# A change to a kernel

A Trainium2 kernel in Tile. Each change is traced through the code before it is run; then its result is given, and at the end why.

## The inputs

From the reference program:

~~~python
D_MODEL = 1024
BATCH = 1
SEQ = 512
DEPTH = 2
CTX_LEN = 256
GRID_W = 64
HEAD_DIM = 64
NA_HEADS = 6
NA_KR = 8
NA_KW = 16
NA_QB = 16
NA_SPAN = NA_QB + NA_KW
SWA_HEADS = 6
SWA_KV_HEADS = 2
SWA_WINDOW = 128
SWA_BLOCK = 128
FNET_GROUPS = 4
FNET_GROUP_DIM = 64
NA_WIDTH = NA_HEADS * HEAD_DIM
SWA_WIDTH = SWA_HEADS * HEAD_DIM
SWA_KV_WIDTH = SWA_KV_HEADS * HEAD_DIM
FNET_WIDTH = FNET_GROUPS * FNET_GROUP_DIM
D_MIX = NA_WIDTH + SWA_WIDTH + FNET_WIDTH
D_IN = 3 * NA_WIDTH + SWA_WIDTH + 2 * SWA_KV_WIDTH + FNET_WIDTH
IN_SPLITS = (NA_WIDTH, 2 * NA_WIDTH, 3 * NA_WIDTH, 3 * NA_WIDTH + SWA_WIDTH,
             3 * NA_WIDTH + SWA_WIDTH + SWA_KV_WIDTH, 3 * NA_WIDTH + SWA_WIDTH + 2 * SWA_KV_WIDTH)
D_FF = 256 * ((8 * D_MODEL // 3 + 255) // 256)
N_SUB = 3
N_MOD = 3 * N_SUB
MACARON_WEIGHT = 0.5
ROPE_BASE = 10000.0
RMS_EPS = 1e-6
NEG_INF = -1e30
kernel_name = 'hybrid_natten_swa_fnet_macaron_dit'
_drawn_inputs = setup_inputs
def setup_inputs(seed: int = 0) -> dict:
    key = jax.random.key(seed)
    ks = jax.random.split(key, 14)
    nrm = jax.random.normal
    f32 = jnp.float32
    return {
        'x': nrm(ks[0], (BATCH, SEQ, D_MODEL), f32),
        'c': nrm(ks[1], (BATCH, D_MODEL), f32),
        'ctx': nrm(ks[2], (BATCH, CTX_LEN, D_MODEL), f32),
        'c_ctx': nrm(ks[3], (D_MODEL,), f32),
        'w_mod': nrm(ks[4], (DEPTH, D_MODEL, N_MOD * D_MODEL), f32) * (0.5 * D_MODEL ** -0.5),
        'b_mod': nrm(ks[5], (DEPTH, N_MOD * D_MODEL), f32) * 0.01,
        'g_pre': 1.0 + 0.01 * nrm(ks[6], (DEPTH, N_SUB, D_MODEL), f32),
        'g_post': 1.0 + 0.01 * nrm(ks[7], (DEPTH, N_SUB, D_MODEL), f32),
        'w_ffn_in': nrm(ks[8], (DEPTH, 2, D_MODEL, 2 * D_FF), f32) * D_MODEL ** -0.5,
        'w_ffn_out': nrm(ks[9], (DEPTH, 2, D_FF, D_MODEL), f32) * D_FF ** -0.5,
        'w_in': nrm(ks[10], (DEPTH, D_MODEL, D_IN), f32) * D_MODEL ** -0.5,
        'w_out': nrm(ks[11], (DEPTH, D_MIX, D_MODEL), f32) * D_MIX ** -0.5,
        'na_rpb': nrm(ks[12], (DEPTH, NA_HEADS, 2 * NA_KR - 1, 2 * NA_KW - 1), f32) * 0.1,
        'swa_sink': nrm(ks[13], (DEPTH, SWA_HEADS), f32) * 0.5,
    }
def setup_inputs(seed=0):
    import zlib
    import numpy as np
    out = dict(_drawn_inputs(seed))
    spreads = {}
    factors = {'b_mod': 2.891, 'g_pre': 8.0, 'g_post': 8.0, 'na_rpb': 8.0, 'swa_sink': 8.0}
    for name, (base, spread) in spreads.items():
        noise = np.random.default_rng([zlib.crc32(name.encode()), seed]).standard_normal(out[name].shape)
        drawn = base * np.exp(spread * noise) if base else spread * noise
        out[name] = __import__('jax').numpy.asarray(drawn.astype(out[name].dtype))
    for name, factor in factors.items():
        out[name] = (out[name] * factor).astype(out[name].dtype)
    return out
~~~

## The kernel

This version passes the check below. Parts that the changes do not touch are left out, as marked.

~~~python
import heapq
from contextlib import ExitStack
import numpy as np
import concourse.bass as bass
import concourse.tile as tile
from concourse import mybir
from concourse.masks import make_identity
F32 = mybir.dt.float32
F32R = mybir.dt.float32r
BF16 = mybir.dt.bfloat16
AF = mybir.ActivationFunctionType
ALU = mybir.AluOpType
PSUM = bass.MemoryType.PSUM
D = 1024
KT = 8
NL = 512
NC = 256
NT = NL + NC
DEPTH = 2
DFF = 2816
NPAIR = DFF // 128
CHUNKS = [3, 3, 3, 3, 3, 3, 4]
# ... lines 23 to 25 left out
NEG = -1e30
NA_ST = [0, 64, 192, 256]
NA_SLOT = [(2, 3), (6, 7), (7, 8), (4, 5)]
# ... lines 29 to 38 left out
WIN_ORDER = ["av0", "aq0", "ak0", "av1", "aq1", "ak1", "av2", "aq2", "ak2", "bv", "bk", "bq0", "bq1", "bq2", "fu0", "fu1"]
class Event:
    def __init__(self):
        self.time, self.val, self.waiters = None, None, []
# ... lines 43 to 48 left out
class Sched:
    LAT = 0.15
    def __init__(self):
        self.busy = {}
# ... lines 53 to 56 left out
    def spawn(self, gen, prio=5):
        th = Thread(gen, prio, self.cur.t if self.cur else 0.0)
        self.alive += 1
        self._advance(th)
    def set(self, ev, val=None):
        ev.time, ev.val = (self.cur.t if self.cur else 0.0), val
        ws, ev.waiters = ev.waiters, []
        for th in ws:
            th.t = max(th.t, ev.time + self.LAT)
            self._advance(th, val)
    def rel(self, name, n=1):
        r = self.res[name]
        r.n += n
        t = self.cur.t if self.cur else 0.0
        while r.waiters:
            r.waiters.sort(key=lambda e: (e[0].prio, e[2]))
            th, k, _ = r.waiters[0]
            if r.n < k:
                break
            r.waiters.pop(0)
            r.n -= k
            th.t = max(th.t, t)
            self._advance(th)
    def _advance(self, th, val=None):
        prev, self.cur = self.cur, th
        try:
            while True:
                y = th.gen.send(val)
                val = None
                if y[0] == "op":
                    th.op = y
                    self.ready.append(th)
                    return
                if y[0] == "wait":
                    ev = y[1]
                    if ev.time is None:
                        ev.waiters.append(th)
# ... lines 94 to 97 left out
                elif y[0] == "acq":
                    r = self.res[y[1]]
                    k = y[2] if len(y) > 2 else 1
                    if r.n < k or any(e[0].prio <= th.prio for e in r.waiters):
                        self.nseq = getattr(self, "nseq", 0) + 1
                        r.waiters.append((th, k, self.nseq))
# ... lines 104 to 109 left out
    def run(self):
        n = 0
        while self.ready:
            best = None
            for th in self.ready:
                e = th.op[1]
                s = max(self.busy.get(e, 0.0), th.t + (0.0 if th.eng == e else self.LAT))
                key = (s, th.prio, n)
                if best is None or key[:2] < best[0][:2]:
                    best = (key, th)
            (s, _, _), th = best
            self.ready.remove(th)
            _, eng, dur, fn = th.op[:4]
            extra = th.op[4] if len(th.op) > 4 else 0.0
            r = fn()
            if LOG is not None:
                LOG.append((getattr(getattr(r, "ins", r), "name", None), eng, s, dur, th.gen.gi_code.co_name if th.gen.gi_yieldfrom is None else th.gen.gi_code.co_name + ">" + th.gen.gi_yieldfrom.gi_code.co_name))
            self.busy[eng] = s + dur
            th.t, th.eng, th.op = s + dur + extra, eng, None
            self._advance(th)
            n += 1
def op(eng, dur, fn, extra=0.0):
    return ("op", eng, dur, fn, extra)
def wait(ev):
    return ("wait", ev)
def acq(name, n=1):
    return ("acq", name, n)
def t_dve(n, ap=False):
    return n / 960.0 + (0.13 if ap else 0.07)
def t_act(n, ap=False):
    return n / 1200.0 + (0.18 if ap else 0.09)
def t_mm(n):
    return n / 2400.0
class Prog:
    def __init__(self, tc, d):
        self.tc, self.nc, self.d = tc, tc.nc, d
        self.S = Sched()
    def setup(self, es):
        tc, nc, d = self.tc, self.nc, self.d
        pool = lambda name, bufs, **k: es.enter_context(tc.tile_pool(name=name, bufs=bufs, **k))
        self.cp = pool("const", 1)
        self.rawp = pool("raw", RAW_W + RAW_M)
        self.wp = pool("w", W_BUFS)
# ... lines 153 to 159 stand in the diff
                     ("pb", 8), ("bias", 2), ("po", 1), ("u", 0), ("v", 0), ("mq", 0)):
            self.S.res[n] = Res(k)
        cp = self.cp
        self.xp = pool("x", 1)
        self.dp = pool("spill", 1, space=bass.MemoryType.DRAM)
        self.spill = self.dp.tile([128, KT * NT], F32, name="spill")
        self.new_x()
        hh = cp.tile([128, KT * NT], F32R, name="hh")
        hl = cp.tile([128, KT * NT], F32R, name="hl")
        y = cp.tile([128, KT * NT], F32, name="y")
        self.all = [t.rearrange("p (k t) -> p k t", k=KT) for t in (hh, hl)]
        self.hh, self.hl = [{"c": t[:, :, :NC], "l": t[:, :, NC:]} for t in self.all]
        self.y = [y[:, i * D : i * D + D] for i in range(6)]
        self.yb = y.rearrange("p (t k e) -> p t k e", t=6, k=KT)
        n = 2 * NT
        self.u = [t[:, :n].rearrange("p (c t) -> p c t", c=2) for t in (hh, hl)]
        self.ab = [t[:, n : n + 6 * NL].rearrange("p (t c e) -> p t c e", t=6, c=2) for t in (hh, hl)]
# ... lines 177 to 184 stand in the diff
        nc.vector.memset(self.nhalf, -0.5)
        self.junk = cp.tile([128, D], BF16, name="junk")
        self.gsd = self.dp.tile([6 * DEPTH, D], F32, name="gsd")
        cs = cp.tile([128, KT, 2], F32, name="cs")
        nc.sync.dma_start(out=cs, in_=d["ccol"])
        self.cs = cp.tile([128, KT, 2], F32, name="cs_act")
        nc.scalar.activation(self.cs, cs, AF.Silu)
        self.sink = cp.tile([128, 12], F32, name="sink")
        self.bmod = cp.tile([128, DEPTH, NMOD], F32, name="bmod")
        self.gpre = cp.tile([128, DEPTH * 24], F32, name="gpre")
        self.gpost = cp.tile([128, DEPTH * 24], F32, name="gpost")
        self.mod = {(l, s): cp.tile([128, NMOD], F32, name=f"mod{l}{s}") for l in range(DEPTH) for s in "cl"}
        for t, n_ in ((self.bmod, "bmod"), (self.gpre, "gpre"), (self.gpost, "gpost"), (self.sink, "sink")):
# ... lines 198 to 200 left out
        self.mod_ev = {(l, c): Event() for l in range(DEPTH) for c in range(9)}
        self.H = {}
        self.gate = {l: Event() for l in range(DEPTH)}
    def new_x(self):
        t = self.xp.tile([128, KT * NT], F32, name="x")
        self.x = [t[:, i * D : i * D + D] for i in range(6)]
    def x_dram(self, t, l, sub):
        if (l, sub) == (0, 0):
            return self.d["ctx"][t * 128 : t * 128 + 128] if t < 2 else self.d["x"][t * 128 - NC : t * 128 - NC + 128]
        return self.spill[:, t * D : t * D + D]
    def bank(self):
        p = self.pb.tile([128, 512], F32, name="b")
        return p
    def items(self):
        d = self.d
        out = []
        def ffn(l, f):
            made = di = 0
            for c in range(len(CHUNKS)):
                need = sum(CHUNKS[: c + 1])
                while made < min(need + 1, NPAIR) or made < K_SKEW:
                    ap = [d["w1"][l, f, 2 * made + h] for h in range(2)]
                    if made < NSTD:
                        out.extend((("w1", l, f, 2 * made + h), [ap[h]]) for h in range(2))
                    else:
                        out.append((("ws", l, f, made), ap))
                    made += 1
                for i in range(CHUNKS[c]):
                    out.append((("w2", l, f, di), [d["w2"][l, f, di]]))
                    di += 1
        for l in range(DEPTH):
            ffn(l, 0)
            out.extend((("win", l, i), [d["win"][l, i]]) for i in range(16))
            out.extend((("dft", l, i), [d["dft"][i]]) for i in range(5 if l == 0 else 4))
            out.extend((("wout", l, i), [d["wout"][l, i]]) for i in range(8))
            ffn(l, 1)
        return out
    def weights(self):
        nc, S = self.nc, self.S
        its = self.items()
        self.W = {}
        for k, _ in its:
# ... lines 243 to 246 left out
        loaded = [[Event() for _ in aps] for _, aps in its]
        def loads():
            yield wait(self.start_w)
            for (key, aps), evs in zip(its, loaded):
                for ap, ev in zip(aps, evs):
                    yield acq("raw_w")
                    raw = self.rawp.tile([128, 1024], F32, name="raw")
                    yield op("sp", 1.45, lambda: nc.sync.dma_start(out=raw, in_=ap), 2.0)
                    S.set(ev, raw)
        def slot():
            wh = self.wp.tile([128, 512], F32R, name="wh")
            wl = self.wp.tile([128, 512], F32R, name="wl")
            return wh, wl
        def block(src, w, ev, after):
            yield op("act", t_act(512), lambda: nc.scalar.activation(w[0], src, AF.Copy))
            S.spawn(low(src, w, ev, after), 0)
        def low(src, w, ev, after):
            yield op("dve", t_dve(512), lambda: nc.vector.tensor_tensor(w[1], src, w[0].bitcast(F32), ALU.subtract))
            after()
            S.set(ev, w)
        def tt(o, a, b, f):
            return op("dve", t_dve(512), lambda: nc.vector.tensor_tensor(o, a, b, f))
        def sums(key, evs):
            rg = yield wait(evs[0])
            left = {0: 4, 1: 2}
            def done(*which):
# ... lines 273 to 308 left out
        def split():
            for (key, _), evs in zip(its, loaded):
                if key[0] == "wout" and key[2] == 0:
                    yield wait(self.gate[key[1]])
                if key[0] != "ws":
                    raw = yield wait(evs[0])
                    for i in range(2):
                        yield acq("w")
                        after = (lambda: S.rel("raw_w")) if i else (lambda: None)
# ... lines 318 to 322 left out
    def tile(self, key):
        w = []
        for ev in self.W[key]:
            h = yield wait(ev)
            w.append(h)
        return w
# ... lines 329 to 332 left out
        nc, S, d = self.nc, self.S, self.d
# ... lines 334 to 355 left out
    def first_mods(self):
        nc, S, d = self.nc, self.S, self.d
        ps = []
        yield acq("pb", 5)
        for _ in range(4):
            p = self.bank()
            ps.append(p)
        pt = self.bank()
# ... lines 364 to 367 left out
                w = [self.wp.tile([128, 512], F32, name=n) for n in ("wh", "wl")]
# ... lines 369 to 425 left out
    def rstd(self, a, b):
# ... lines 427 to 432 left out
        R = self.np.tile([128, 1], F32, name="R")
        yield op("pool", 0.47, lambda: nc.gpsimd.tensor_tensor(R, r, self.nhalf, op=ALU.pow))
        return R
    def rows(self, post, streams):
        nc, S = self.nc, self.S
# ... lines 438 to 448 left out
    def chain(self, gi, src, post, pre, out=False):
        nc, S = self.nc, self.S
        s, lo, hi = self.groups[gi]
        prio = self.prio[s, lo, hi]
        tiles = (2 * gi, 2 * gi + 1)
        ready = [Event(), Event()]
        INV = 1.0 / 32.0
        def one(t):
            y, x = self.y[t], lambda: self.x[t]
            if src is not None:
                ss = self.np.tile([128, 2], F32, name="ss")
                sq, zs = [Event(), Event()], [Event(), Event()]
                def half(h):
                    yield wait(src[t, h])
# ... lines 463 to 466 left out
                    rows = yield wait(self.row_ev[post])
# ... lines 468 to 479 left out
                R = yield from self.rstd(ss[:, 0:1], ss[:, 1:2])
# ... lines 481 to 497 left out
            R = yield from self.rstd(s2, None)
# ... lines 499 to 509 left out
        HH, HL = self.all
        fin = [Event() for _ in range(4)]
        yb = self.yb[:, tiles[0] : tiles[0] + 2]
        o = tiles[0] * 128
        def split(j, bank):
            yield wait(self.pre_ev[pre])
            a, sh = self.col["a", pre[0], pre[1], s], self.col["sh", pre[0], pre[1], s]
            for i, k in enumerate((2 * j, 2 * j + 1)):
                src = bank[:, i * 256 : i * 256 + 256].rearrange("p (t e) -> p t e", t=2)
# ... lines 519 to 531 left out
        def turn(j, bank):
            for i in range(2):
                for t in range(2):
                    c = (2 * i + t) * 128
                    r = nc.tensor.transpose(bank[:, c : c + 128], yb[:, t, 2 * j + i, :], self.ident)
            return r
        for j in range(4):
            yield acq("pb")
            bank = self.bank()
# ... lines 541 to 547 left out
        for o, (h, lo) in zip(outs, acts):
            mm(o, lhsT=w[0], rhs=h, start=start, stop=False)
            mm(o, lhsT=w[0], rhs=lo, start=False, stop=False)
        for o, (h, lo) in zip(outs, acts):
# ... lines 552 to 563 left out
    def ffn(self, l, f, streams, nxt):
        nc, S = self.nc, self.S
# ... lines 566 to 570 left out
        N = (NT - o0) // 2
        half = [slice(o0, o0 + N), slice(o0 + N, NT)]
        HH, HL = self.all
        tiles = list(range(0 if has_c else 2, 6))
        NH = len(tiles) // 2
# ... lines 576 to 578 left out
        def evac(i, parts):
# ... lines 580 to 585 left out
            def part(gate, up, banks, lo, n, ready, e):
# ... lines 587 to 612 left out
        ps, ready, left = {}, {}, {}
# ... lines 614 to 620 left out
        def group(gi):
            s, lo, hi = grp3[gi]
# ... lines 623 to 642 left out
        def sums():
# ... lines 644 to 662 left out
            left = {t: 4 * NH for t in places}
# ... lines 664 to 721 left out
        def product(i, out, wname, bname, start):
            w = yield wait(self.W["ws", l, f, i, wname])
            for k in range(4):
                if bname in direct:
                    k0, t = direct[bname]
                    hi, lo = HH[:, k0 + k, half[t]], HL[:, k0 + k, half[t]]
                else:
                    yield wait(tev[bname])
                    hi, lo = (places[bname](j, k, 1)[:, 0, :] for j in range(2))
# ... lines 731 to 733 left out
        def pair7(i):
            yield acq("pb", 3)
            A, B, E = [self.bank()[:, :N] for _ in range(3)]
            e = {n: Event() for n in ("p1", "p2", "p3", "p4", "p5", "p6", "p7", "a1", "a5", "a6", "a7")}
            def out():
# ... lines 739 to 743 left out
                fin = last_half if i == NPAIR - 1 else [Event(), Event()]
# ... lines 745 to 793 left out
            def p(n, o, wname, bname, start, need=None):
                if need:
                    yield wait(e[need])
# ... lines 797 to 815 left out
        def yacc(t, h, p, c, e, prio=None):
# ... lines 817 to 819 left out
            dst = self.y[t][:, h * 512 : h * 512 + 512]
# ... lines 821 to 827 left out
        def down(c):
# ... lines 829 to 831 left out
            def part(bank, t, h, ks, rel):
# ... lines 833 to 840 left out
            if not last:
                for h in range(2):
                    for t in tiles:
                        yield acq("pb")
                        bank = self.bank()
# ... lines 846 to 871 left out
        for c in range(len(CHUNKS)):
            need = sum(CHUNKS[: c + 1])
# ... lines 874 to 879 left out
    def mix(self, l, ctx_out, nxt):
        nc, S, d = self.nc, self.S, self.d
# ... lines 882 to 888 left out
        done = {n: Event() for n in names}
        T = {}
        def tables():
# ... lines 892 to 899 left out
            for n in ("bq0", "bq1", "bq2", "bk"):
                yield wait(done[n])
            S.rel("q", 2)
        tab = Event()
        S.spawn(tables(), 1)
        def evac(name, pl, pc, rels):
# ... lines 906 to 918 left out
            if n2 in ("av", "bv"):
                offs = [0, 128] + [NC + o for o in ((0, 128, 256, 384, 64, 192, 320) if n2 == "av" else (0, 128, 256, 384))]
                dst = self.va[:, :, int(name[2]) * 128 : int(name[2]) * 128 + 128] if n2 == "av" else self.vb
                for i in range(0, len(offs), 3):
                    part = offs[i : i + 3]
# ... lines 924 to 931 left out
            if n2 in ("bq", "bk"):
                yield wait(tab)
# ... lines 934 to 937 left out
                yield op("dve", t_dve(NL), lambda: nc.vector.tensor_tensor(tm, tm, self.sin, ALU.mult))
                yield op("dve", t_dve(NL), lambda: nc.vector.tensor_tensor(q, q, self.cos, ALU.mult))
                yield op("dve", t_dve(NL), lambda: nc.vector.tensor_tensor(q, q, tm, ALU.add))
                S.rel("q")
            S.set(done[name])
        O = {(s, k): Event() for s in "lc" for k in range(KT)}
        fnet_done = Event()
        fin_u = [Event() for _ in range(2)]
        def u_split(c, outs):
            for src, lo, hi in reversed(list(zip(outs, (NC, 0), (NT, NC)))):
                yield op("act", t_act(hi - lo), lambda: nc.scalar.activation(self.u[0][:, c, lo:hi], src, AF.Copy))
                yield op("dve", t_dve(hi - lo), lambda: nc.vector.tensor_tensor(
                    self.u[1][:, c, lo:hi], src, self.u[0][:, c, lo:hi].bitcast(F32), ALU.subtract))
            S.rel("pb", len(outs))
            S.set(fin_u[c])
        def out_split(s, kt, ps, rels, gate=None):
            if gate is not None:
                yield wait(gate)
            hh, hl = self.hh[s][:, kt, :], self.hl[s][:, kt, :]
            n = NL if s == "l" else NC
            yield op("act", t_act(n), lambda: nc.scalar.activation(hh, ps, AF.Copy))
            yield op("dve", t_dve(n), lambda: nc.vector.tensor_tensor(hl, ps, hh.bitcast(F32), ALU.subtract))
# ... lines 960 to 962 left out
        def fnet():
# ... lines 964 to 967 left out
            yield op("sp", 0.4, lambda: nc.sync.dma_start(out=cs_raw[:, :256], in_=d["cs64"]), 2.0)
# ... lines 969 to 971 left out
            yield op("act", t_act(256), lambda: nc.scalar.activation(csh, cs_raw[:, :256], AF.Copy))
            yield op("dve", t_dve(256), lambda: nc.vector.tensor_tensor(csl, cs_raw[:, :256], csh.bitcast(F32), ALU.subtract))
# ... lines 974 to 976 left out
            fin = {}
            def ab_split(tt, pb, e):
                v = pb.rearrange("p (c e) -> p c e", c=2)
                yield op("act", t_act(512), lambda: nc.scalar.activation(self.ab[0][:, tt], v, AF.Copy))
                yield op("dve", t_dve(512), lambda: nc.vector.tensor_tensor(self.ab[1][:, tt], v, self.ab[0][:, tt].bitcast(F32), ALU.subtract))
# ... lines 982 to 988 left out
            for tt in [2, 3, 4, 5] + ([0, 1] if ctx_out else []):
                yield acq("pb")
                pb = self.bank()
                for c in range(2):
                    yield op("pe", 3 * t_mm(256), lambda: one(tt, c, pb[:, c * 256 : c * 256 + 256]))
                fin[tt] = Event()
                S.spawn(ab_split(tt, pb, fin[tt]), 1)
            S.rel("q")
            wi = 0
            for s, tts, n in [("l", [2, 3, 4, 5], NL)] + ([("c", [0, 1], NC)] if ctx_out else []):
                po = []
                for _ in range(2):
                    yield acq("pb")
                    p = self.bank()
                    po.append(p)
                k = off = 0
                total = len(tts) * 2
                for j, tt in enumerate(tts):
# ... lines 1007 to 1009 left out
                    yield wait(fin[tt])
                    for part in range(2):
                        wh, wl = self.cut(w, off, n)
                        off += n
                        def prod(c):
                            ah, al = (t[:, tt, c, part * 128 : part * 128 + 128] for t in self.ab)
                            o = po[c][:, :n]
                            nc.tensor.matmul(o, lhsT=ah, rhs=wh, start=(k == 0), stop=False)
                            nc.tensor.matmul(o, lhsT=ah, rhs=wl, start=False, stop=False)
                            return nc.tensor.matmul(o, lhsT=al, rhs=wh, start=False, stop=(k == total - 1))
                        for c in range(2):
                            yield op("pe", 3 * t_mm(n), lambda: prod(c))
                        k += 1
                    if off == 1024:
                        S.rel("w", 2)
                        off = 0
# ... lines 1026 to 1081 stand in the diff
                yield acq("pb")
                po["t"] = self.bank()
# ... lines 1084 to 1183 stand in the diff
                        kt = t + (3 if kind == "b" else 0)
                        s, lo, n = ("c", 0, NC) if kind == "c" else ("l", NC, NL)
                        q = T[f"aq{kt}" if kt < 3 else f"bq{kt - 3}"][:, lo : lo + n]
                        src = po["t"][:, :n]
                        if kind == "a":
                            yield op("act", t_act(n), lambda: nc.scalar.activation(nat(q), perm(src), AF.Copy))
                        else:
                            yield op("act", t_act(n), lambda: nc.scalar.activation(q, src, AF.Copy))
                        S.rel("pb")
                        S.rel("po")
                        yield from out_split(s, kt, q, [], fnet_done)
                    S.spawn(finish(), 1)
            S.set(self.gate[l])
            yield acq("mq")
            for _ in range(W_BUFS):
                yield acq("u")
                S.rel("w")
            for _ in range(4):
                yield acq("v")
                S.rel(self.vslots.pop(0))
        yield acq("pb", 6)
        pcs, pls = [], []
        for i in range(4):
            if i % 2 == 0:
                pc = self.bank()
            pcs.append(pc[:, i % 2 * NC : i % 2 * NC + NC])
            pls.append(self.bank())
        alldone = Event()
        left = [len(grp3)] * 4
        def group(gi):
            s, lo, hi = grp3[gi]
            yield wait(self.H[l, 1, grp3[gi]])
            for i in range(4):
# ... lines 1217 to 1220 left out
                yield from self.proj(w, [grp3[gi]], [pcs[i] if s == "c" else pls[i][:, lo:hi]])
                S.rel(lock)
                left[i] -= 1
                if left[i] == 0:
# ... lines 1225 to 1231 left out
        def slots(n):
            for _ in range(n):
                yield acq("w")
                S.rel("u")
        def vslots(name):
            yield acq(name)
            self.vslots.append(name)
            S.rel("v")
        self.vslots = []
        for n in "ssgg":
            S.spawn(vslots(n), -1)
# ... lines 1243 to 1246 left out
        for i in range(4, 16):
# ... lines 1248 to 1250 left out
            outs = [self.bank()]
            if wc:
                outs.append(self.bank()[:, :NC])
            if i >= 14:
                fu.append(outs)
# ... lines 1256 to 1263 left out
        tiles = list(range(0 if ctx_out else 2, 6))
        order = [6, 7, 0, 1, 2, 3, 4, 5]
        evs = {(t, h): Event() for t in tiles for h in range(2)}
        S.spawn(self.rows(nxt[0], "cl" if ctx_out else "l"), 0)
        for gi in range(tiles[0] // 2, 3):
            S.spawn(self.chain(gi, evs, *nxt), self.prio[self.groups[gi]])
        HH, HL = self.all
        def ycopy(t, lo, n, bank, e):
# ... lines 1272 to 1275 left out
        def outp(t, bank, n, tile0, rel):
            per = 512 // n
            for i, k in enumerate(order):
                yield wait(O["c" if t < 2 else "l", k])
                hi = tile0 + i // per
                w = yield wait(self.W["wout", l, hi // 2][hi % 2])
# ... lines 1282 to 1286 left out
        for q in range(2):
            for t in tiles:
                yield acq("pb")
                bank = self.bank()
                yield from outp(t, bank, 256, 4 * q, t == tiles[-1])
                S.spawn(ycopy(t, 256 * q, 256, bank, evs[t, 0] if q else None), 2)
        for t in tiles:
            yield acq("pb")
            bank = self.bank()
            yield from outp(t, bank, 512, 8, t == tiles[-1])
            S.spawn(ycopy(t, 512, 512, bank, evs[t, 1]), 1 + 0.01 * t)
        for n in names:
            if n[:2] not in ("av", "bv", "fu"):
                S.rel("g")
    def run(self, es):
        nc, S, d = self.nc, self.S, self.d
        self.setup(es)
        groups = self.groups = [("c", 0, 256), ("l", 0, 256), ("l", 256, 512)]
        self.prio = {g: 1 + 0.1 * i for i, g in enumerate(groups)}
        subs = [(l, s) for l in range(DEPTH) for s in range(3)]
        self.H = {(l, s, g): Event() for l, s in subs for g in groups}
        self.pre_ev = {k: Event() for k in subs}
        self.post_ev = {k: Event() for k in subs}
        self.start_w, self.start_m = Event(), Event()
        self.x_ev = [Event() for _ in range(6)]
        self.spilled = {(l, s, t): Event() for l, s in subs for t in range(6)}
        self.xback = {(l, s, t): Event() for l, s in subs for t in range(6)}
        self.row_ev, self.row_left = {k: Event() for k in subs}, {}
        cb = self.cb
        def start():
            for t in range(6):
                yield op("sp", 1.45, lambda: nc.sync.dma_start(out=self.x[t], in_=self.x_dram(t, 0, 0)), 2.0)
                S.set(self.x_ev[t])
            yield wait(self.start_w)
            yield op("sp", 2.9, lambda: nc.sync.dma_start(out=cb, in_=d["cb"]), 2.0)
            yield op("act", 1.8, lambda: nc.scalar.activation(cb, cb, AF.Silu))
            S.set(self.start_m)
        def main():
            for l in range(DEPTH):
                last = l == DEPTH - 1
                yield from self.ffn(l, 0, "cl", ((l, 0), (l, 1)))
                yield from self.mix(l, not last, ((l, 1), (l, 2)))
                yield from self.ffn(l, 1, "l" if last else "cl", ((l, 2), None if last else (l + 1, 0), last))
        S.spawn(self.first_mods(), 0)
        S.spawn(start(), 1)
        self.weights()
        S.spawn(self.mods(), 9)
        for k in subs:
            S.spawn(self.make_pre(*k), 8)
            S.spawn(self.make_post(*k), 8)
        for gi, g in enumerate(groups):
            S.spawn(self.chain(gi, None, None, (0, 0)), self.prio[g])
        S.spawn(main(), 5)
        with self.tc.manual_schedule():
            S.run()
        assert S.alive == 0, "blocked threads"
def _layout(x, c, ctx, c_ctx, w_mod, b_mod, g_pre, g_post, w_ffn_in, w_ffn_out, w_in, w_out, na_rpb, swa_sink):
    f = np.float32
    A = lambda t: np.ascontiguousarray(t)
    o = {}
    o["x"], o["ctx"] = A(x[0]), A(ctx[0])
    both = np.stack([c[0], c_ctx])
    o["ccol"] = A(both.reshape(2, KT, 128).transpose(2, 1, 0))
    o["cb"] = A(np.broadcast_to(both[None], (128, 2, D)))
    o["wmod0"] = A(w_mod[0][:, : 2 * D].reshape(KT, 128, 2, D).transpose(0, 2, 1, 3)).reshape(16, 128, D)
    o["wmodT"] = A(w_mod.transpose(0, 2, 1)).reshape(DEPTH, NMOD, 128, D)
    o["bmod"] = A(b_mod.reshape(DEPTH, NMOD, 128).transpose(2, 0, 1))
    o["gpre"] = A(g_pre.reshape(DEPTH * 3 * KT, 128).T)
    o["gpost"] = A(g_post.reshape(DEPTH * 3 * KT, 128).T)
    o["sink"] = A(np.broadcast_to(swa_sink.reshape(1, 12), (128, 12)))
    o["w1"] = A(w_ffn_in.reshape(DEPTH, 2, KT, 128, 2, NPAIR, 128).transpose(0, 1, 5, 4, 3, 2, 6)).reshape(DEPTH, 2, 2 * NPAIR, 128, D)
    w2 = w_ffn_out.reshape(DEPTH, 2, NPAIR, 128, 2, 512)
    tiles, k0 = [], 0
    for n in CHUNKS:
        tiles.append(w2[:, :, k0 : k0 + n].transpose(0, 1, 4, 2, 3, 5).reshape(DEPTH, 2, n, 2, 128, 512))
        k0 += n
    o["w2"] = A(np.concatenate(tiles, axis=2).transpose(0, 1, 2, 4, 3, 5)).reshape(DEPTH, 2, NPAIR, 128, D)
    e = np.arange(128)
    pairs = lambda base, t: np.concatenate([base + t * 64 + np.arange(64), base + (3 + t) * 64 + np.arange(64)])
    col = {"bv": BV + e, "bk": BK + e, "fu0": FU + e, "fu1": FU + 128 + e}
    for t in range(3):
        col[f"aq{t}"], col[f"ak{t}"], col[f"av{t}"], col[f"bq{t}"] = t * 128 + e, 384 + t * 128 + e, 768 + t * 128 + e, pairs(BQ, t)
    cols = [col[n] for n in WIN_ORDER]
    o["win"] = A(np.stack([w_in[:, :, cc].reshape(DEPTH, KT, 128, 128).transpose(0, 2, 1, 3).reshape(DEPTH, 128, D) for cc in cols], axis=1))
    rows = np.concatenate([np.arange(384)] + [pairs(384, t) for t in range(3)] + [np.arange(768, 1024)])
    wo = w_out[:, rows].reshape(DEPTH, KT, 128, D)[:, [6, 7, 0, 1, 2, 3, 4, 5]]
    quarters = wo[..., :512].reshape(DEPTH, 2, 4, 128, 2, 256).transpose(0, 4, 1, 3, 2, 5).reshape(DEPTH, 4, 128, D)
    halves = wo[..., 512:].reshape(DEPTH, 4, 2, 128, 512).transpose(0, 1, 3, 2, 4).reshape(DEPTH, 4, 128, D)
    o["wout"] = A(np.concatenate([quarters, halves], axis=1))
    jb = np.arange(4)[:, None, None, None, None]
    qc = np.arange(16)[None, :, None, None, None]
    qr = np.arange(8)[None, None, :, None, None]
    ks = np.arange(32)[None, None, None, :, None]
    kr = np.arange(8)[None, None, None, None, :]
    kst = np.array([0, 8, 24, 32])[:, None, None, None, None]
    qcol, kcol = jb * 16 + qc, kst + ks
    ws = np.clip(qcol - 8, 0, 48)
    ok = (kcol >= ws) & (kcol < ws + 16)
    ro = np.broadcast_to(kr - qr + 7, (4, 16, 8, 32, 8))
# ... lines 1386 to 1392 stand in the diff
    p = np.arange(128)
    ang = (pos[(p % 64) // 32] * inv[p % 16][:, None]).astype(f)
# ... lines 1395 to 1403 stand in the diff
        return np.cos(a) * s, np.sin(a) * s
    C, S = cs(64, 1 / 8.0)
    z = np.zeros((64, 64))
    bd = lambda M: np.block([[M, z], [z, M]])
    o["cs64"] = np.concatenate([bd(C), bd(S)], axis=1).astype(f)
    C, S = cs(NL, NL ** -0.5)
    big = np.concatenate([C, -S], axis=1).reshape(4, 128, D)
    C, S = cs(NC, NC ** -0.5)
    small = np.concatenate([C, -S], axis=1).reshape(2, 128, 512).transpose(1, 0, 2).reshape(1, 128, D)
    o["dft"] = np.concatenate([big, small]).astype(f)
    return o
def build(nc, arrays):
    from contextlib import ExitStack
    d = {n: nc.dram_tensor(n, a.shape, mybir.dt.from_np(a.dtype), kind="ExternalInput").ap() for n, a in arrays.items()}
    d["out"] = nc.dram_tensor("out", (NL, D), F32, kind="ExternalOutput").ap()
    with tile.TileContext(nc) as tc:
        with ExitStack() as es:
            Prog(tc, d).run(es)
def kernel(x, c, ctx, c_ctx, w_mod, b_mod, g_pre, g_post, w_ffn_in, w_ffn_out, w_in, w_out, na_rpb, swa_sink):
    import concourse.bacc as bacc
    from concourse.bass_utils import run_bass_kernel_spmd
    arrays = _layout(*(np.asarray(a) for a in (x, c, ctx, c_ctx, w_mod, b_mod, g_pre, g_post, w_ffn_in, w_ffn_out, w_in, w_out, na_rpb, swa_sink)))
# ... lines 1426 to 1429 left out
    return np.ascontiguousarray(out).reshape(1, NL, D)
~~~

## The check

Each version is built for the chip and then run in the instruction-level simulator with its race detector on. The run must end, and the outputs must be finite and agree with the reference within bounds. A version can fail by a data race, a semaphore race, a deadlock, NaN or inf, wrong values, a read of memory that it has not written, or a refusal by the build. The simulator fills memory that was never written with NaN and refuses most reads of bytes that still belong to an earlier tile. Tile gives a tile its slot at its first write; tiles of one tag take their slots in the order in which the code first writes them, while other ready work may be reordered; a deadlock over slots is found when the kernel is built.

## Change 1, to the kernel above

~~~diff
--- before.py
+++ after.py
@@ -153,7 +153,7 @@
         self.gp = pool("g", G_BUFS)
         self.sp = pool("s", S_BUFS)
         self.qp = pool("q", Q_BUFS)
-        self.tp = pool("tiny", 4)
+        self.tp = pool("tiny", 8)
         self.np = pool("norm", 6)
         self.pb = pool("pb", 8, space=PSUM)
         for n, k in (("w", W_BUFS), ("raw_w", RAW_W), ("raw_m", RAW_M), ("g", G_BUFS), ("s", S_BUFS), ("q", Q_BUFS),
@@ -177,8 +177,8 @@
         self.va = y[:, : 9 * 384].rearrange("p (s e) -> p s e", s=9)
         self.vb = y[:, 9 * 384 : 9 * 384 + 6 * 128].rearrange("p (s e) -> p s e", s=6)
         o = 9 * 384 + 6 * 128
-        self.bias = [y[:, o : o + 512], y[:, o + 512 : o + 1024]]
-        self.swm = y[:, o + 2 * NL : o + 2 * NL + 640]
+        self.bias = [y[:, o : o + 768], y[:, o + 768 : o + 1536]]
+        self.swm = y[:, o + 1536 : o + 1920]
         self.ident = cp.tile([128, 128], F32, name="ident")
         make_identity(nc, self.ident)
         self.nhalf = cp.tile([128, 1], F32, name="nhalf")
@@ -1026,56 +1026,73 @@
                 for c in range(2):
                     S.spawn(out_split(s, 6 + c, po[c][:, :n], ["pb"]), 1)
             S.set(fnet_done)
-        def softmax(ps, add, init, P, lo, hi, sink, after):
-            for i, p in enumerate(ps):
-                a, b = lo + i * 512, min(hi, lo + i * 512 + 512)
+        def head(P, pt, reads, init, n, sink, gotten):
+            for c, w, src, add in reads:
                 mx = self.tp.tile([128, 1], F32, name="mx")
-                yield op("dve", t_dve(b - a, i > 0 or sink is not None), lambda: nc.vector.tensor_tensor_reduce(
-                    P[:, a:b], p[:, : b - a], add[:, a - lo : b - lo], 1.0, init, ALU.add, ALU.max, mx))
+                yield op("dve", t_dve(w, not isinstance(init, float)), lambda: nc.vector.tensor_tensor_reduce(
+                    P[:, c : c + w], src, add, 1.0, init, ALU.add, ALU.max, mx))
                 init = mx
-            after()
+            gotten()
             nm = self.tp.tile([128, 1], F32, name="nm")
             yield op("dve", 0.07, lambda: nc.vector.tensor_scalar(nm, mx, -1.0, None, ALU.mult))
-            e = hi
+            e = n
             if sink is not None:
-                yield op("pool", 0.1, lambda: nc.gpsimd.tensor_copy(P[:, hi : hi + 1], sink))
-                e = hi + 1
+                yield op("pool", 0.1, lambda: nc.gpsimd.tensor_copy(P[:, n : n + 1], sink))
+                e = n + 1
             sm = self.tp.tile([128, 1], F32, name="sm")
-            yield op("act", t_act(e - lo, True), lambda: nc.scalar.activation(P[:, lo:e], P[:, lo:e], AF.Exp, bias=nm, accum_out=sm))
+            yield op("act", t_act(e, True), lambda: nc.scalar.activation(P[:, :e], P[:, :e], AF.Exp, bias=nm, accum_out=sm))
             rc = self.tp.tile([128, 1], F32, name="rc")
             yield op("dve", 0.08, lambda: nc.vector.reciprocal(rc, sm))
-            yield op("dve", t_dve((hi - lo) // 2, True), lambda: nc.vector.tensor_scalar(P[:, lo:hi], P[:, lo:hi], rc, None, ALU.mult))
-        def unit(slot, smm, add, init, lo, hi, sink, cols, vs, po, where, after, fin):
-            nb = (hi - lo + 511) // 512
+            yield op("dve", t_dve(n // 2, True), lambda: nc.vector.tensor_scalar(P[:, :n], P[:, :n], rc, None, ALU.mult))
+            for i in range(0, n // 128, 4):
+                blocks = range(i, min(i + 4, n // 128))
+                yield acq("pb")
+                pb = self.bank()
+                def turn():
+                    for j, b in enumerate(blocks):
+                        r = nc.tensor.transpose(pb[:, j * 128 : j * 128 + 128], P[:, b * 128 : b * 128 + 128], self.ident)
+                    return r
+                yield op("pe", 0.11 * len(blocks), turn)
+                m = len(blocks) * 128
+                dst = pt[i // 4][:, :m]
+                if S.busy["act"] <= S.busy["dve"]:
+                    yield op("act", t_act(m), lambda: nc.scalar.activation(dst, pb[:, :m], AF.Copy))
+                else:
+                    yield op("dve", t_dve(m), lambda: nc.vector.tensor_copy(dst, pb[:, :m]))
+                S.rel("pb")
+        def unit(kind, nb, mms, reads, n, sinks, vs, wide, po, cols, after, fin):
             yield acq("pb", nb)
             ps = [self.bank() for _ in range(nb)]
-            for n, q, k, o in smm:
-                dst = ps[(o - lo) // 512][:, (o - lo) % 512 : (o - lo) % 512 + n]
-                yield op("pe", 4 * t_mm(n), lambda: nc.tensor.matmul(dst, lhsT=q, rhs=k, start=True, stop=True))
-            if slot is None:
-                P = self.wp.tile([128, 512], F32, name="wh")
-                pt = [self.wp.tile([128, 512], F32, name="wl")]
-            else:
-                P = (self.sp if slot == "s" else self.gp).tile([128, NT], F32, name=slot)
-                pt = [self.wp.tile([128, 512], F32, name=n) for n in ("wh", "wl")]
-            add_ap = yield from add()
-            def rel():
-                S.rel("pb", nb)
-                after()
-            yield from softmax(ps, add_ap, init, P, lo, hi, sink, rel)
-            for i in range(0, len(cols), 4):
-                part = cols[i : i + 4]
-                yield acq("pb")
-                pb = self.bank()
-                for j, o in enumerate(part):
-                    yield op("pe", 0.11, lambda: nc.tensor.transpose(pb[:, j * 128 : j * 128 + 128], P[:, o : o + 128], self.ident))
-                n = len(part) * 128
-                dst = pt[i // 4][:, :n]
-                if S.busy["act"] <= S.busy["dve"]:
-                    yield op("act", t_act(n), lambda: nc.scalar.activation(dst, pb[:, :n], AF.Copy))
+            def scores():
+                for b, c, w, q, k in mms:
+                    r = nc.tensor.matmul(ps[b][:, c : c + w], lhsT=q, rhs=k, start=True, stop=True)
+                return r
+            yield op("pe", sum(4 * t_mm(m[2]) for m in mms), scores)
+            yield from tables_ready(kind, after)
+            pts, done2 = [], [Event(), Event()]
+            left = [2]
+            def gotten():
+                left[0] -= 1
+                if left[0] == 0:
+                    S.rel("pb", nb)
+                    if kind == "a":
+                        S.rel("bias")
+            def run(h, P, pt):
+                sink = sinks[h]
+                rd = [(c, w, ps[b][:, o : o + w], add) for c, w, b, o, add in reads[h]]
+                yield from head(P, pt, rd, NEG if sink is None else sink, n, sink, gotten)
+                S.set(done2[h])
+            for h in range(2):
+                if wide is None:
+                    P = self.wp.tile([128, 512], F32, name="wh")
+                    pt = [self.wp.tile([128, 512], F32, name="wl")]
                 else:
-                    yield op("dve", t_dve(n), lambda: nc.vector.tensor_copy(dst, pb[:, :n]))
-                S.rel("pb")
+                    P = (self.sp if wide[h] == "s" else self.gp).tile([128, NT], F32, name=wide[h])
+                    pt = [self.wp.tile([128, 512], F32, name=nm) for nm in ("wh", "wl")]
+                pts.append(pt)
+                S.spawn(run(h, P, pt), 3)
+            for e in done2:
+                yield wait(e)
             if "ev" not in po:
                 po["ev"] = Event()
                 yield acq("po")
@@ -1084,100 +1101,87 @@
                 S.set(po["ev"])
             else:
                 yield wait(po["ev"])
-            out = po["t"][where]
             def pv():
-                for j, v in enumerate(vs):
-                    r = nc.tensor.matmul(out, lhsT=v, rhs=pt[j // 4][:, j % 4 * 128 : j % 4 * 128 + 128], start=(j == 0), stop=(j == len(vs) - 1))
+                for j in range(n // 128):
+                    for h in range(2):
+                        r = nc.tensor.matmul(po["t"][64 * h : 64 * h + 64, cols], lhsT=vs[h][j],
+                                             rhs=pts[h][j // 4][:, j % 4 * 128 : j % 4 * 128 + 128],
+                                             start=(j == 0), stop=(j == n // 128 - 1))
                 return r
-            yield op("pe", 0.22 * len(vs), pv)
-            S.rel("u")
-            if slot is not None:
-                self.vslots.append(slot)
-                S.rel("v")
+            yield op("pe", 0.25 * (n // 128), pv)
+            S.rel("u", 2)
+            if wide is not None:
+                self.vslots.extend(wide)
+                S.rel("v", 2)
             S.set(fin)
-        bias_ev = [Event() for _ in range(24)]
+        bias_ev = [Event() for _ in range(12)]
         def biases():
             yield wait(tab)
             for b in self.bias:
-                yield op("pool", 0.3, lambda: nc.gpsimd.memset(b[:, 256:], 0.0))
+                yield op("pool", 0.3, lambda: nc.gpsimd.memset(b[:, 256:512], 0.0))
             S.set(zero_ev)
-            for u in range(24):
+            for u in range(12):
                 yield acq("bias")
                 b = self.bias[u % 2]
-                yield op("sp", 0.4, lambda: nc.sync.dma_start(out=b[:, :256], in_=d["bias"][l, u // 4, u % 4]), 2.0)
-                S.set(bias_ev[u], b)
+                yield op("sp", 0.73, lambda: nc.sync.dma_start(
+                    out=b.rearrange("p (h k) -> p h k", h=3)[:, 0:3:2], in_=d["bias"][l, u // 4, u % 4]), 2.0)
+                S.set(bias_ev[u])
         zero_ev = Event()
-        zero = self.bias[0][:, 256:]
-        nothing = lambda: None
+        zero = self.bias[0][:, 256:512]
+        def tables_ready(kind, u):
+            yield wait(bias_ev[u] if kind == "a" else zero_ev)
         def attention():
             S.spawn(biases(), 0)
             for kind, ts in [("a", (0, 1, 2))] + ([("c", (0, 1, 2))] if ctx_out else []) + [("b", (0, 1, 2))] + ([("c", (3, 4, 5))] if ctx_out else []):
                 for t in ts:
                     po = {}
-                    need = {"a": [f"aq{t}", f"ak{t}", f"av{t}"], "b": [f"bq{t}", "bk", "bv"]}.get(kind)
-                    if need is None:
-                        need = [f"aq{t}", f"ak{t}", f"av{t}"] if t < 3 else [f"bq{t - 3}", "bk", "bv"]
-                    for n in need:
-                        yield wait(done[n])
+                    near = kind == "a" or kind == "c" and t < 3
+                    need = [f"aq{t}", f"ak{t}", f"av{t}"] if near else [f"bq{t % 3}", "bk", "bv"]
+                    for nm in need:
+                        yield wait(done[nm])
                     fins = []
-                    for hp in range(2):
-                        rows = slice(64 * hp, 64 * hp + 64)
-                        for j in range(2 if kind == "c" else 4):
-                            yield acq("u")
-                            vslot = None
-                            if kind == "b":
-                                yield acq("v")
-                                vslot = self.vslots.pop(0)
-                            fin = Event()
-                            fins.append(fin)
-                            after = nothing
-                            sink, init = None, NEG
-                            if kind == "a":
-                                h = 2 * t + hp
-                                u = h * 4 + j
-                                q, k = T[f"aq{t}"], T[f"ak{t}"]
-                                qq = q[rows, NC + j * 128 : NC + j * 128 + 128]
-                                st = NC + NA_ST[j]
-                                smm = [(256, qq, k[rows, st : st + 256], 0), (256, qq, k[rows, :NC], 256)]
-                                lo, hi = 0, 512
-                                vs = [self.va[:, sl, h * 64 : h * 64 + 64] for sl in NA_SLOT[j] + (0, 1)]
-                                def add(u=u):
-                                    b = yield wait(bias_ev[u])
-                                    return b
-                                after = lambda: S.rel("bias")
-                            elif kind == "c":
-                                lo, hi = 0, NC
-                                if t < 3:
-                                    q, k = T[f"aq{t}"], T[f"ak{t}"]
-                                    vs = [self.va[:, sl, t * 128 + hp * 64 : t * 128 + hp * 64 + 64] for sl in (0, 1)]
-                                else:
-                                    q, k = T[f"bq{t - 3}"], T["bk"]
-                                    vs = [self.vb[:, sl, hp * 64 : hp * 64 + 64] for sl in (0, 1)]
-                                    h = 3 * hp + t - 3
-                                    sink = init = self.sink[:, l * 6 + h : l * 6 + h + 1]
-                                smm = [(256, q[rows, j * 128 : j * 128 + 128], k[rows, :NC], 0)]
-                                def add():
-                                    yield wait(zero_ev)
-                                    return zero
-                            else:
-                                q, k = T[f"bq{t}"], T["bk"]
-                                h = 3 * hp + t
-                                sink = init = self.sink[:, l * 6 + h : l * 6 + h + 1]
-                                qq = q[rows, NC + j * 128 : NC + j * 128 + 128]
-                                b0 = NC + j * 128
-                                smm = [(256, qq, k[rows, :NC], 128), (128, qq, k[rows, b0 : b0 + 128], 384)]
-                                if j > 0:
-                                    smm.append((128, qq, k[rows, b0 - 128 : b0], 0))
-                                if j < 3:
-                                    smm.append((128, qq, k[rows, b0 + 128 : b0 + 256], 512))
-                                lo, hi = (128 if j == 0 else 0), (512 if j == 3 else 640)
-                                slot = {0: 1 + j, 128: 0, 256: 1, 384: 2 + j, 512: 3 + j}
-                                vs = [self.vb[:, slot[o], hp * 64 : hp * 64 + 64] for o in range(lo, hi, 128)]
-                                def add(lo=lo, hi=hi):
-                                    yield wait(tab)
-                                    return self.swm[:, lo:hi]
-                            cols = list(range(lo, hi, 128))
-                            S.spawn(unit(vslot, smm, add, init, lo, hi, sink, cols, vs, po, (rows, slice(j * 128, j * 128 + 128)), after, fin), 3)
+                    q, k = T[need[0]], T[need[1]]
+                    R = [slice(0, 64), slice(64, 128)]
+                    hq = [2 * t, 2 * t + 1] if near else [t % 3, 3 + t % 3]
+                    sinks = [None, None] if near else [self.sink[:, l * 6 + h : l * 6 + h + 1] for h in hq]
+                    va = lambda h, sl: self.va[:, sl, hq[h] * 64 : hq[h] * 64 + 64] if near else self.vb[:, sl, h * 64 : h * 64 + 64]
+                    for j in range(2 if kind == "c" else 4):
+                        yield acq("u", 2)
+                        wide = None
+                        if kind == "b":
+                            yield acq("v", 2)
+                            wide = [self.vslots.pop(0) for _ in range(2)]
+                        fin = Event()
+                        fins.append(fin)
+                        q0 = j * 128 + (0 if kind == "c" else NC)
+                        qq = [q[r, q0 : q0 + 128] for r in R]
+                        ctx = [k[r, :NC] for r in R]
+                        if kind == "a":
+                            st = NC + NA_ST[j]
+                            lat = [k[r, st : st + 256] for r in R]
+                            buf = self.bias[(4 * t + j) % 2]
+                            nb, n = 2, 512
+                            mms = [(0, 0, 256, qq[0], lat[0]), (1, 0, 256, qq[1], ctx[1]),
+                                   (0, 256, 256, qq[0], ctx[0]), (1, 256, 256, qq[1], lat[1])]
+                            reads = [[(0, 512, h, 0, buf[:, 256 * h : 256 * h + 512])] for h in range(2)]
+                            sl = NA_SLOT[j]
+                            vs = [[va(0, x) for x in sl + (0, 1)], [va(1, x) for x in (0, 1) + sl]]
+                        elif kind == "c":
+                            nb, n = 2, 256
+                            mms = [(h, 0, 256, qq[h], ctx[h]) for h in range(2)]
+                            reads = [[(0, 256, h, 0, zero)] for h in range(2)]
+                            vs = [[va(h, x) for x in (0, 1)] for h in range(2)]
+                        else:
+                            j0, j1 = max(j - 1, 0), min(j + 2, 4)
+                            w = (j1 - j0) * 128
+                            lat = [k[r, NC + j0 * 128 : NC + j1 * 128] for r in R]
+                            nb, n = 3, w + 256
+                            mms = [(2, 0, 256, qq[0], ctx[0]), (1, 0, w, qq[1], lat[1]),
+                                   (0, 0, w, qq[0], lat[0]), (2, 256, 256, qq[1], ctx[1])]
+                            m0 = (j0 - j + 1) * 128
+                            reads = [[(0, w, h, 0, self.swm[:, m0 : m0 + w]), (w, 256, 2, 256 * h, zero)] for h in range(2)]
+                            vs = [[va(h, x) for x in list(range(2 + j0, 2 + j1)) + [0, 1]] for h in range(2)]
+                        S.spawn(unit(kind, nb, mms, reads, n, sinks, vs, wide, po, slice(j * 128, j * 128 + 128), 4 * t + j, fin), 3)
                     def finish(fins=fins, po=po, t=t, kind=kind):
                         for e in fins:
                             yield wait(e)
@@ -1386,7 +1390,7 @@
     co = np.broadcast_to(np.clip(kcol - qcol + 15, 0, 30), (4, 16, 8, 32, 8))
     b = na_rpb[:, :, ro, co]
     b = np.where(np.broadcast_to(ok, ro.shape), b, np.array(NEG, na_rpb.dtype))
-    o["bias"] = A(b.reshape(DEPTH, 6, 4, 128, 256))
+    o["bias"] = A(b.reshape(DEPTH, 3, 2, 4, 128, 256).transpose(0, 1, 3, 4, 2, 5))
     t = np.arange(NL)
     inv = (f(10000.0) ** (-np.arange(16, dtype=f) / f(16))).astype(f)
     pos = np.stack([(t // 64).astype(f), (t % 64).astype(f)])
@@ -1395,9 +1399,9 @@
     o["cos"] = A(np.cos(ang.astype(np.float64)).astype(f))
     o["sin"] = A((np.sin(ang.astype(np.float64)) * np.where(p % 32 < 16, -1.0, 1.0)[:, None]).astype(f))
     q, k = np.arange(128)[:, None], np.arange(128)[None, :]
-    m = np.zeros((128, 640), f)
+    m = np.zeros((128, 384), f)
     m[:, :128] = np.where(k >= q, 0.0, NEG)
-    m[:, 512:] = np.where(k <= q, 0.0, NEG)
+    m[:, 256:] = np.where(k <= q, 0.0, NEG)
     o["swm"] = m
     def cs(n, s):
         a = 2 * np.pi * ((np.arange(n)[:, None] * np.arange(n)[None, :]) % n) / n
~~~

### Trace

1. The diff, hunk by hunk.
- `tiny` pool (tags mx, nm, sm, rc): bufs 4 to 8.
- `self.bias`: two views of `y`, 768 wide each; `swm` moves to o+1536, 384 wide.
- `softmax` becomes `head` and takes in the transposes and the copies into `pt`. `unit` now serves two heads: all score matmuls in one op, two `run` threads, tags wh, wl, s, g, resources pb, u, v, bias.
- `pv` interleaves the heads in `po["t"]`, partitions 0–63 and 64–127.
- `biases`: 12 events, memset of columns 256:512, one strided DMA into thirds 0 and 2; `tables_ready` is new.
- `attention`: one unit per (t, j); new `mms`, `reads`, `vs`, `nb`.
- `_layout`: `bias` becomes [DEPTH,3,4,128,2,256]; `swm` becomes [128,384].

2. Do the views fit in `y`? o = 3456 + 768 = 4224. The bias buffers span 4224–4992 and 4992–5760, `swm` 5760–6144. `y` has 8·768 = 6144 columns, so the fit is exact and the views are disjoint. The `swm` load and any `cos`/`sin` views lie in left-out lines.

3. Bias data. The DMA target `[:, 0:3:2]` is [128,2,256], matching `d["bias"][l, u//4, u%4]`; third 0 holds head 2t, third 2 head 2t+1. Head 0 adds `buf[:, 0:512]` = [bias | 0] onto bank 0 = [lat | ctx]. Head 1 adds `buf[:, 256:768]` = [0 | bias] onto bank 1 = [ctx | lat]. `vs` uses `sl + (0, 1)` and `(0, 1) + sl`, the same orders. u = 4t+j = `after`; u=0 uses buffer 0, u=5 buffer 1, u=11 buffer 1, as `(4 * t + j) % 2` gives. The memset precedes `S.set(zero_ev)` and every `bias_ev`. `bias` is acquired 12 times and released once per "a" unit, after both reduces are traced, so DMA u+2 follows them in trace order.

4. Kind "b" indices. j=0: j0=0, j1=2, w=256, m0=128, mask columns 128:384 = [0 | k≤q], n=512. j=1: w=384, m0=0, n=640. j=3: j0=2, j1=4, w=256, m0=0, [k≥q | 0]. `vb` slots 2+j0… match the old map (previous block 1+j, own block 2+j). `P[:, n : n + 1]` reaches column 640 of 768. With n=640 the transposes run i=0 (4 blocks into `pt[0]`) and i=4 (1 block into `pt[1]`), and `pv` reads exactly those columns. `hq = [t%3, 3+t%3]` equals the old `3*hp+t`.

5. Closures. `va` is evaluated at once inside the list comprehensions. Each `op` lambda in `head` runs before its generator resumes, so `init`, `mx`, `blocks`, `dst` hold the current values. For "c" with t≥3 the sink goes to column 256 of a 512-wide tile. Nothing is stale here.

6. The score matmuls on TensorE. `qq[0]` and `k[R[0]]` start at partition 0, `qq[1]` and `k[R[1]]` at partition 64, each with K=64. The Trainium skill, "TensorE: Matmul & The Clock Gate", states that the row tile follows the start partition of the operands and that matmuls in distinct row groups run concurrently. Which banks does each row tile write?
- "a": tile 0 writes bank 0 twice, tile 64 writes bank 1 twice. No shared bank.
- "c": bank h for head h. No shared bank.
- "b": `(2, 0, 256, qq[0], ctx[0])` writes bank 2 columns 0:256 from row tile 0; `(2, 256, 256, qq[1], ctx[1])` writes bank 2 columns 256:512 from row tile 64. Both have M=128, so all four quadrants are shared.

7. Does anything order those two writes? They are the first and fourth matmul of one `scores()` call, on one PSUM tile `ps[2]`, with no reader between them and disjoint columns. Tile gives two TensorE instructions queue order only, which is not enough across row tiles; no semaphore lies between them. The Trainium skill, "PSUM — Partial Sum Buffer", says different row tiles cannot access one bank at the same time, that software must synchronise them, and that such writes raise the collision error. The two matmuls in between reduce the overlap in practice: matmuls start and end in program order, matmul 2 occupies row tile 64 ahead of matmul 4, and matmul 3 follows matmul 1 on row tile 0. Starting in order does not state that matmul 4 starts after matmul 1 has completed; neither waits on a completion. In the old code each unit served one `hp` and acquired its own banks, so no bank was written from two row tiles. The pair is new, and it appears in every "b" unit, first at l=0, t=0, j=0. This is an unordered PSUM bank conflict.

8. Written-bits in bank 2, and banks 0 and 1 of "a": each matmul has `start=True, stop=True`. The second clears bits, not data, and nothing accumulates, so the values hold.

9. `pv`. Both operands have K=128, so one row tile. Head 0 writes partitions 0–63 (quadrants 0, 1), head 1 partitions 64–127 (quadrants 2, 3). At j=0 each `start` clears only its own quadrants, so head 1's start leaves head 0's group intact. A unit's `pv` is one op, so no other unit's `start` falls inside the group. Column tiles may share a bank. Sound.

10. Reads of bank 2: both heads read it with `tensor_tensor_reduce` on VectorE only, one PSUM input each. `gotten` releases `nb` banks after both heads. The transposes take a fresh bank per trip, read by one engine.

11. Slots. An "a" unit takes `u` 2 and allocates 2 wh and 2 wl; a "b" unit likewise 2 wh and 2 wl (the `pt` pairs) plus two wide tiles; the releases match. `vslots` holds four names, so two "b" units run at once, 6 banks held, released before the transposes need more than the remaining ones; `po` holds one. A unit's reduces need no further bank, so its `nb` always comes back. `acq("u", 2)` needs `W_BUFS` ≥ 2 converted, and that value is left out. The resource pb counts 8, but `bank()` tiles get slots at first write; holders never exceed 8 live tiles. At most about eight `head` threads use tiny tags; a "b" head has two mx tiles, and the first is freed by the second reduce, which needs a slot; four "b" heads hold at most 4 first tiles of 8. No cycle shows.

12. Weighing. Layout, masks, accumulation groups and counts close. The one fault left in the printed lines is step 7: two row tiles writing bank `ps[2]` in the "b" units with queue order alone. It builds, and it is in the instruction stream on every schedule. The doubt is whether the two intervening matmuls count as ordering. A slot deadlock is only possible through left-out constants and ranks below. The forecast is a PSUM bank conflict reported as a data race.

Verdict before the run: it fails with a data race (chance of passing: 42 in 100).

### Result

The version failed with a data race.

~~~text
PsumBankConflict: PSUM bank conflict (core 0): PE WRITE(b_7212) and the earlier PE WRITE(b_7212) both use PSUM bank 3, partitions 0-31, and nothing orders them: the earlier instruction is PE instruction #3952 and engine PE is only synchronized with PE instructions through #3921. PSUM collision: two Tensor Engine matmuls from different row tiles (stationary operands at SBUF partitions 0 and 64, tiling mode 64x128) write the same PSUM bank quadrant (partitions 0-127 and 0-127) without ordering. The PE array runs different row tiles of one tiling mode concurrently; on trn2 this is NRT error 1004 (PSUM_COLLISION) at 4 or more fp32 columns per matmul and silently wrong sums at 1-2 columns.
Prior Instruction I-7222 :  PE Matmult wait:S[DVE_49]>=909 out=[dt.float32@b_7212_set:[[512, 128], [1, 256]]] in=[dt.float32@g_6983_set:[[768, 64], [1, 256]], dt.float32@g_7162_set+256:[[768, 64], [1, 128]]] start_tensor_calc=True stop_tensor_calc=True tile_size=(64, 128) tile_position=(0, 0) 
Current Instruction I-7225 :  PE Matmult out=[dt.float32@b_7212_set+256:[[512, 128], [1, 256]]] in=[dt.float32@g_6983_set+49152:[[768, 64], [1, 256]], dt.float32@g_7162_set+49408:[[768, 64], [1, 128]]] start_tensor_calc=True stop_tensor_calc=True tile_size=(64, 128) tile_position=(64, 0)  update:S[PE_49]++1
~~~

## Trying a fix

Step 7 found this. I-7222, tile_position (0, 0), writes b_7212 from column 0; I-7225, (64, 0), writes it from column 256: the two ctx matmuls into ps[2], bank 3. A repair must give each row tile its own bank; "a" and "c" already do.

~~~diff
--- before.py
+++ after.py
@@ -1176,9 +1176,9 @@
                             w = (j1 - j0) * 128
                             lat = [k[r, NC + j0 * 128 : NC + j1 * 128] for r in R]
-                            nb, n = 3, w + 256
+                            nb, n = 4, w + 256
                             mms = [(2, 0, 256, qq[0], ctx[0]), (1, 0, w, qq[1], lat[1]),
-                                   (0, 0, w, qq[0], lat[0]), (2, 256, 256, qq[1], ctx[1])]
+                                   (0, 0, w, qq[0], lat[0]), (3, 0, 256, qq[1], ctx[1])]
                             m0 = (j0 - j + 1) * 128
-                            reads = [[(0, w, h, 0, self.swm[:, m0 : m0 + w]), (w, 256, 2, 256 * h, zero)] for h in range(2)]
+                            reads = [[(0, w, h, 0, self.swm[:, m0 : m0 + w]), (w, 256, 2 + h, 0, zero)] for h in range(2)]
                             vs = [[va(h, x) for x in list(range(2 + j0, 2 + j1)) + [0, 1]] for h in range(2)]
                         S.spawn(unit(kind, nb, mms, reads, n, sinks, vs, wide, po, slice(j * 128, j * 128 + 128), 4 * t + j, fin), 3)
~~~

Head 0 now writes banks 0 and 2 and head 1 banks 1 and 3, so no tile is shared between row tiles, and each reduce reads its own head's context scores. A "b" unit takes four of eight banks at once and frees them without needing another. With one bank for po, two for fnet and one for the output product, four remain. Left-out holders of banks, or a fault in later instructions, are the remaining risk. Chance of passing: 80 in 100.

The patched version passed the check.

The run confirms that a separate bank for each head's context scores clears the conflict and that no slot deadlock follows in the build; the patched version was not run on a chip. It cures the fault without adding a wait between the heads. It gives up one bank per "b" unit: two such units want all eight, so with `po` holding one their score banks cannot be held together. At `w == 256` two banks would suffice. Separate banks were not the only repair, as the "must" above has it: a completion wait between the two matmuls would also order them. The count of four remaining banks is no bound either: `fnet` can take further banks while its earlier ones are still being copied out, and the heads take banks for their transposes.

## Why change 1 failed

The rule that decides is in the message and in the Trainium skill, "PSUM — Partial Sum Buffer": different row tiles must not write one bank × quadrant together, disjoint columns included, and software must order them. The old `unit` served one `hp`, so each score tile had one row tile.

On trn2 an overlap at 256 columns gives error 1004. Whether these two overlap, the message does not settle.

The trace in hindsight. The forecast was right. Steps 6 and 7 decided it, naming the exact pair. The stationary operand's offset 49408 = 64·768 + 256 is partition 64, query column `NC`, which confirms j=0; l=0, t=0 is only likely.

Step 7 overstates once: "no bank was written from two row tiles". The 8 `pb` banks were reused by both `hp` values; what held is one row tile per score tile, with reuse ordered by the earlier tile's release.

The doubt of step 12 is settled for the checker: the two intervening matmuls order nothing. Step 2 (`swm` load) and step 11 (`W_BUFS`) rested on left-out lines, and step 11's "about eight" was a guess; the patched version keeps those lines and showed no deadlock. Step 3 concludes too much about `bias`: the resource counts releases and does not say which unit gave them, so a release by unit u+1 ahead of unit u would let DMA u+2 be traced before unit u's reduces. The count alone does not exclude that order; the run of the patched version showed no wrong values. The trace named no second fault, and the run of the patched version showed none.

To carry over. When a change packs matmuls whose operands start at different partitions (here 0 and 64, with K=64) into shared PSUM tiles, list the banks each row tile writes. A bank × quadrant written by both in one tiling mode needs a cure, such as separate tiles, a completion wait or an explicit drain, even at disjoint columns and with other matmuls in between.
